# A change to a kernel

A Trainium2 kernel in Tile. Each change is traced through the code before it is run; then its result is given, and at the end why.

## The inputs

From the reference program:

~~~python
D_MODEL = 1024
BATCH = 1
SEQ = 2048
DEPTH = 1
N_MIXERS = 2
N_MEM = 256
MIX_WIDTH = D_MODEL
MEM_HEADS = 4
MEM_WIDTH = MIX_WIDTH // 4
MEM_HEAD_DIM = MEM_WIDTH // MEM_HEADS
MAIN_WIDTH = MIX_WIDTH - MEM_WIDTH
MLA_HEADS = 12
QK_NOPE = 64
QK_ROPE = 32
V_HEAD = MAIN_WIDTH // MLA_HEADS
Q_LORA = (3 * D_MODEL) // 8
KV_LORA = D_MODEL // 4
ROPE_THETA = 10000.0
Q_BLOCK = 128
FNET_GROUPS = 4
FNET_GROUP_DIM = MAIN_WIDTH // FNET_GROUPS
EPS = 1e-6
MLA_IN = Q_LORA + KV_LORA + QK_ROPE + MEM_WIDTH + MIX_WIDTH
FNET_IN = MAIN_WIDTH + MEM_WIDTH + MIX_WIDTH
kernel_name = "hybrid_mla_fnet_memory_encoder"
_drawn_inputs = setup_inputs
def setup_inputs(seed: int = 0) -> dict:
    key = jax.random.key(seed)
    ks = jax.random.split(key, 24)
    f32 = jnp.float32
    def w(k, shape, fan_in):
        return jax.random.normal(k, shape, f32) * (fan_in ** -0.5)
    def gain(k, n):
        return 1.0 + 0.02 * jax.random.normal(k, (n,), f32)
    x = jax.random.normal(ks[0], (BATCH, SEQ, D_MODEL), f32)
    mem = jax.random.normal(ks[1], (BATCH, N_MEM, D_MODEL), f32)
    offsets = jax.random.randint(ks[2], (BATCH, 1), 0, 1024, dtype=jnp.int32)
    positions = (jnp.arange(SEQ, dtype=jnp.int32)[None, :] + offsets).astype(jnp.int32)
    return {
        "x": x,
        "mem": mem,
        "positions": positions,
        "norm_g_l0": gain(ks[3], D_MODEL),
        "w_in_l0": w(ks[4], (D_MODEL, MLA_IN), D_MODEL),
        "q_norm_g_l0": gain(ks[5], Q_LORA),
        "kv_norm_g_l0": gain(ks[6], KV_LORA),
        "w_uq_l0": w(ks[7], (Q_LORA, MLA_HEADS * (QK_NOPE + QK_ROPE)), Q_LORA),
        "w_ukv_l0": w(ks[8], (KV_LORA, MLA_HEADS * (QK_NOPE + V_HEAD)), KV_LORA),
        "mem_norm_g_l0": gain(ks[9], D_MODEL),
        "w_mem_kv_l0": w(ks[10], (D_MODEL, 2 * MEM_WIDTH), D_MODEL),
        "w_out_l0": w(ks[11], (MIX_WIDTH, D_MODEL), MIX_WIDTH),
        "norm_g_l1": gain(ks[12], D_MODEL),
        "w_in_l1": w(ks[13], (D_MODEL, FNET_IN), D_MODEL),
        "w_fnet_l1": w(ks[14], (FNET_GROUPS, FNET_GROUP_DIM, FNET_GROUP_DIM), FNET_GROUP_DIM),
        "mem_norm_g_l1": gain(ks[15], D_MODEL),
        "w_mem_kv_l1": w(ks[16], (D_MODEL, 2 * MEM_WIDTH), D_MODEL),
        "w_out_l1": w(ks[17], (MIX_WIDTH, D_MODEL), MIX_WIDTH),
        "final_norm_g": gain(ks[18], D_MODEL),
    }
def setup_inputs(seed=0):
    import zlib
    import numpy as np
    out = dict(_drawn_inputs(seed))
    spreads = {}
    factors = {'norm_g_l0': 8.0,
     'q_norm_g_l0': 8.0,
     'kv_norm_g_l0': 8.0,
     'mem_norm_g_l0': 8.0,
     'final_norm_g': 2.903}
    for name, (base, spread) in spreads.items():
        noise = np.random.default_rng([zlib.crc32(name.encode()), seed]).standard_normal(out[name].shape)
        drawn = base * np.exp(spread * noise) if base else spread * noise
        out[name] = __import__('jax').numpy.asarray(drawn.astype(out[name].dtype))
    for name, factor in factors.items():
        out[name] = (out[name] * factor).astype(out[name].dtype)
    return out
~~~

## The kernel

This version passes the check below. Parts that the changes do not touch are left out, as marked.

~~~python
from contextlib import ExitStack
import concourse.bass as bass
import concourse.tile as tile
from concourse import mybir
from concourse.masks import make_identity
from concourse._compat import with_exitstack
F16 = mybir.dt.float16
F32 = mybir.dt.float32
BF16 = mybir.dt.bfloat16
I32 = mybir.dt.int32
AF = mybir.ActivationFunctionType
ALU = mybir.AluOpType
AX = mybir.AxisListType
PSUM = bass.MemoryType.PSUM
P = 128
SEQ = 2048
DM = 1024
NT = SEQ // P
NK = DM // P
NMEM = 256
HEADS = 12
NPAIR = HEADS // 2
NOPE = 64
ROPE = 32
QKD = NOPE + ROPE
VD = 64
MHEADS = 4
QL = 384
KVL = 256
QMEM = 256
NW1 = QL + KVL + ROPE + QMEM
HW1 = NW1 // 2
NPT = NT // 2
GATE = 1024
EPS = 1e-6
CH = 512
NCH = SEQ // CH
TPC = CH // P
WS = 64.0
IWS = 1.0 / WS
XS = 16.0
XW = 1.0 / (XS * WS)
BS = 1.0 / 16.0
WO_AT = [(40 + (8 + 8 * i) // 16, (8 + 8 * i) % 16, f, i) for i in range(8) for f in (0, 1)]
WO_AT += [(43 + (24 + 6 * i) // 16, (24 + 6 * i) % 16, f, i) for i in range(8) for f in (0, 2)]
LN16 = 2.772588722239781
SC_MLA = 1.0 / float(96.0 ** 0.5)
SC_MEM = 1.0 / 8.0
MROW = 64.0
INV_FREQ = [1.0, 0.5623413324356079, 0.3162277638912201, 0.17782793939113617,
# ... lines 51 to 53 left out
PI = 3.141592653589793
TWO_PI_PARTS = [6.28125, 0.0019354820251464844, -1.7484555314695172e-07]
MAGIC = 12582912.0
@with_exitstack
def kernel_body(ctx: ExitStack, tc: tile.TileContext, a, out: bass.AP):
# ... lines 59 to 63 left out
    sb = ctx.enter_context(tc.tile_pool(name="sb", bufs=1))
    ps = ctx.enter_context(tc.tile_pool(name="ps", bufs=1, space=PSUM))
    pin = [False]
    class Ordered:
        def __init__(self, eng):
            self.eng = eng
        def __getattr__(self, name):
            f = getattr(self.eng, name)
            def g(*args, **kw):
                ins = f(*args, **kw)
                if pin[0]:
                    tc.keep_in_program_order(ins)
                return ins
            return g
    vec, act, gps = Ordered(nc.vector), Ordered(nc.scalar), Ordered(nc.gpsimd)
    dram = ctx.enter_context(tc.tile_pool(name="dram", bufs=1, space=bass.MemoryType.DRAM))
    TAGS = {"B": 29, "V": 4, "W1": 9, "cn": 4, "st": 4, "sm": 2,
            "sc": 3, "m": 3, "pv": 2}
    cnt = [0]
    def T(tag, shape, dt):
        cnt[0] += 1
        return sb.tile(shape, dt, tag=tag, bufs=TAGS[tag], name=f"{tag}_{cnt[0]}")
    def PT(tag):
        cnt[0] += 1
        return ps.tile([P, 512], F32, tag=tag, bufs=TAGS[tag], name=f"ps_{tag}_{cnt[0]}")
    strict = [False]
    def mm(o, lhsT, rhs, start, stop):
        ins = nc.tensor.matmul(o, lhsT, rhs, start=start, stop=stop, skip_group_check=True)
        if strict[0]:
            tc.keep_in_program_order(ins)
        return ins
    def transpose(o, i):
        ins = nc.tensor.transpose(o, i, ident)
        if strict[0]:
            tc.keep_in_program_order(ins)
    def stt(o, i0, s, i1, op0, op1):
        vec.scalar_tensor_tensor(out=o, in0=i0, scalar=s, in1=i1, op0=op0, op1=op1)
    def tsc(o, i, s1, s2, op0, op1):
        vec.tensor_scalar(out=o, in0=i, scalar1=s1, scalar2=s2, op0=op0, op1=op1)
    def acopy(o, i, scale=1.0):
        act.activation(o, i, AF.Copy, scale=scale)
    def evac_hilo(hi, lo, p, scale=1.0):
        acopy(hi, p, scale)
        if scale == 1.0:
            vec.tensor_tensor(lo, p, hi, op=ALU.subtract)
        else:
            stt(lo, p, scale, hi, ALU.mult, ALU.subtract)
    mhalf = sb.tile([P, 2], F32, name="mhalf")
    gps.memset(mhalf, -0.5)
    warm = T("st", [P, 1], F32)
    act.activation(warm, mhalf[:, 0:1], AF.Sin)
    ident = sb.tile([P, P], F32, name="ident")
    make_identity(nc, ident)
    ident16 = sb.tile([P, P], F16, name="ident16")
    vec.tensor_copy(ident16, ident)
    ctab = sb.tile([P, NT, 16], F32, name="ctab")
    stab = sb.tile([P, NT, 16], F32, name="stab")
    cqT = sb.tile([P, 2, 3, SEQ], F16, tag="cq", bufs=1, name="cqT")
    ckvT = sb.tile([P, 2, 2, SEQ], F16, tag="ckv", bufs=1, name="ckvT")
    def load(o, i):
        tc.keep_in_program_order(nc.sync.dma_start(o, i))
    def rsqrt(v, r, t):
        gps.tensor_tensor(r, v, mhalf[:, 0:v.shape[-1]], op=ALU.pow)
        if v.shape[-1] == 1:
            stt(t, v, r, r, ALU.mult, ALU.mult)
        else:
            vec.tensor_tensor(t, r, r, op=ALU.mult)
            vec.tensor_tensor(t, t, v, op=ALU.mult)
        tsc(t, t, -0.5, 1.5, ALU.mult, ALU.add)
        vec.tensor_tensor(r, r, t, op=ALU.mult)
    def rms_rows(src, junk, n, scale=1.0):
        st = T("st", [P, 4], F32)
        act.activation(junk, src, AF.Square, scale=scale, accum_out=st[:, 0:1])
        tsc(st[:, 1:2], st[:, 0:1], 1.0 / n, EPS, ALU.mult, ALU.add)
        rsqrt(st[:, 1:2], st[:, 2:3], st[:, 3:4])
        return st[:, 2:3]
    def row_norm(xn):
        hT = T("B", [P, 2, NK, P], F16)
        r = rms_rows(xn, hT[:, 0].rearrange("p k t -> p (k t)").bitcast(BF16), DM)
        vec.tensor_scalar(out=xn, in0=xn, scalar1=r, scalar2=None, op0=ALU.mult)
        return hT
    def row_T(xn, hT, scale=1.0):
        for hf in range(2):
            pt = PT("m")
            for k in range(4):
                kk = hf * 4 + k
                transpose(pt[:, k * P:(k + 1) * P], xn[:, kk * P:(kk + 1) * P])
            p3 = pt.rearrange("p (k t) -> p k t", k=4)
            evac_hilo(hT[:, 0, hf * 4:hf * 4 + 4, :], hT[:, 1, hf * 4:hf * 4 + 4, :], p3, scale)
    def split_w(hi, lo, src, s=WS):
        acopy(hi, src, s)
        stt(lo, src, s, hi, ALU.mult, ALU.subtract)
    def rope(t1, t2, c, s, pa, pb, pc):
        gps.tensor_tensor(pa, t1, c, op=ALU.mult)
        gps.tensor_tensor(pb, t2, s, op=ALU.mult)
        gps.tensor_tensor(pc, t1, s, op=ALU.mult)
        gps.tensor_tensor(t1, pa, pb, op=ALU.subtract)
        gps.tensor_tensor(pa, t2, c, op=ALU.mult)
        gps.tensor_tensor(t2, pa, pc, op=ALU.add)
    gcol = sb.tile([P, 2 * NK], F32, name="gcol")
    nc.sync.dma_start(gcol, a["gcols"])
    junk = sb.tile([P, QL], BF16, name="junk")
    raws = {}
    W1r = {}
    def load_xT(t):
        raws[t] = T("B", [P, DM], F32)
        load(raws[t], a["xT"][t])
    def load_w1(k):
        W1r[k] = T("B", [P, NW1], F32)
        load(W1r[k], w_in[k * P:(k + 1) * P, 0:NW1])
    KORD = (0, 4, 1, 5, 2, 6, 3, 7)
    load_w1(0)
    load_xT(0)
    load_w1(4)
    load_xT(1)
    for k in KORD[2:]:
        load_w1(k)
    load_xT(2)
    load_xT(3)
    gc = T("cn", [P, QL + KVL], F32)
    load(gc[:, 0:QL], a["q_norm_g_l0"].partition_broadcast(P))
    load(gc[:, QL:QL + KVL], a["kv_norm_g_l0"].partition_broadcast(P))
    posi = T("cn", [P, 2 * NT], F32)
    load(posi[:, 0:NT].bitcast(I32), a["posT"])
    load(posi[:, NT:NT + 16], a["inv_freq"].partition_broadcast(P))
    gx = sb.tile([P, NK], F32, name="gx")
    vec.tensor_scalar(out=gx, in0=gcol[:, 0:NK], scalar1=XS, scalar2=None, op0=ALU.mult)
    vec.tensor_scalar(out=gcol, in0=gcol, scalar1=WS, scalar2=None, op0=ALU.mult)
    rt = sb.tile([P, NT, 3], F32, name="rt")
    def stats(t):
        xs = T("V", [P, DM], F32)
        load(xs, x[t * P:(t + 1) * P, :])
        r = rms_rows(xs, xs, DM)
        gps.tensor_scalar(out=rt[:, t, 0:1], in0=r, scalar1=XW, scalar2=None, op0=ALU.mult)
    def make_tables():
        w = T("cn", [P, 560], F32)
        fr = posi[:, NT:NT + 16]
        posc = w[:, 16:32]
        vec.tensor_copy(posc, posi[:, 0:NT].bitcast(I32))
        angf = w[:, 32:288]
        kf = w[:, 288:544]
        a3 = angf.rearrange("p (t f) -> p t f", t=NT)
        vec.tensor_tensor(a3, posc.unsqueeze(2).to_broadcast([P, NT, 16]),
                                fr.unsqueeze(1).to_broadcast([P, NT, 16]), op=ALU.mult)
        tsc(kf, angf, 1.0 / (2.0 * PI), MAGIC, ALU.mult, ALU.add)
        vec.tensor_scalar(out=kf, in0=kf, scalar1=-MAGIC, scalar2=None, op0=ALU.add)
        for c in TWO_PI_PARTS:
            stt(angf, kf, -c, angf, ALU.mult, ALU.add)
        tsc(angf, angf, PI, -PI, ALU.min, ALU.max)
        act.activation(stab.rearrange("p t f -> p (t f)"), angf, AF.Sin)
# ... lines 214 to 217 left out
    def hilo(dst, src, eng):
        acopy(dst[0], src)
        eng.tensor_tensor(dst[1], src, dst[0], op=ALU.subtract)
        return dst
    def gain(xr):
        x3 = xr.rearrange("p (k t) -> p k t", k=NK)
        vec.tensor_tensor(x3, x3, gx.unsqueeze(2).to_broadcast([P, NK, P]), op=ALU.mult)
    def scale(xr):
        acopy(xr, xr, XS)
    def x_steps(i, pre):
        o = ops[i] = {}
        H = DM // 2
        def sub(out, i0, i1, op=ALU.subtract):
            gps.tensor_tensor(out, i0, i1, op=op)
        def two(name, src, eng):
            w = T("W1", [P, 2, H], F16)
            o[name] = hilo((w[:, 0], w[:, 1]), src, eng)
        def first():
            x0, x1 = raws[2 * i], raws[2 * i + 1]
            pre(x0)
            pre(x1)
        hs = []
        def second():
            x0, x1 = raws.pop(2 * i), raws.pop(2 * i + 1)
            w = T("B", [P, 2, DM], F16)
            hilo((w[:, 0], w[:, 1]), x0, vec)
            o["A11"] = (w[:, 0, 0:H], w[:, 1, 0:H])
            o["A12"] = (w[:, 0, H:DM], w[:, 1, H:DM])
            hs.extend((x0[:, 0:H], x0[:, H:DM], x1[:, 0:H], x1[:, H:DM]))
            two("A22", hs[3], vec)
        def third():
            x0a, x0b, x1a, x1b = hs
            sub(x1b, x1a, x1b, ALU.add)
            sub(x1a, x1a, x0a)
            sub(x0a, x0a, x1b)
            two("S2", x0a, vec)
            sub(x0b, x0b, x0a, ALU.add)
            two("S3", x1a, gps)
            two("S1", x1b, gps)
            two("S4", x0b, gps)
        return [first, second, third]
    def prod_mm(ps_, i, an, wn, start, stop, blk, cols=None, js=range(4), fill=None):
        hi, lo = ops[i][an]
        for j in js:
# ... lines 262 to 265 left out
            if cols is None:
                o = ps_[:, 0:wh.shape[-1]]
            else:
                o, wh, wl = ps_[:, cols], wh[:, cols], wl[:, cols]
            mm(o, lo[:, js_], wh, start and j == 0, False)
# ... lines 271 to 274 left out
    def w1(name, j, hl):
        return W1b[(name, j)][:, hl, :]
    def w1_row(k):
        t = T("B", [P, 2, 2, HW1], F16)
        r2 = W1r[k].rearrange("p (b c) -> p b c", b=2)
        acopy(t[:, :, 0], r2, gcol[:, k:k + 1])
        stt(t[:, :, 1], r2, gcol[:, k:k + 1], t[:, :, 0], ALU.mult, ALU.subtract)
        for b in range(2):
            W1b[("B%d%d" % (1 + k // 4, 1 + b), k % 4)] = t[:, b]
    def w1_split(name, j, dst, src, eng):
        W1b[(name, j)] = dst
        hilo((dst[:, 0], dst[:, 1]), src, eng)
    w1h, w1t = {}, {}
    def w1_sum(n, j):
        g, gg = gcol[:, j:j + 1], gcol[:, j + 4:j + 5]
        if n == 0:
            r1, r2 = W1r[j], W1r[j + 4]
            w1h[j] = (r1[:, 0:HW1], r1[:, HW1:NW1], r2[:, 0:HW1], r2[:, HW1:NW1])
            w1t[j] = T("B", [P, 2, 2, HW1], F16)
        b11, b12, b21, b22 = w1h[j]
        if n == 0:
            gps.tensor_tensor(b11, b12, b11, op=ALU.subtract)
            acopy(b22, b22, gg)
        elif n == 1:
            stt(b12, b12, g, b22, ALU.mult, ALU.subtract)
            stt(b22, b11, g, b22, ALU.mult, ALU.subtract)
            acopy(w1t[j][:, 0, 0], b22)
        elif n == 2:
            W1b[("T2", j)] = d = w1t[j][:, 0]
            vec.tensor_tensor(d[:, 1], b22, d[:, 0], op=ALU.subtract)
        elif n == 3:
            if j % 2 == 0:
                w1t["T3"] = T("B", [P, 2, 2, HW1], F16)
            w1_split("T3", j, w1t["T3"][:, j % 2], b12, vec)
        elif n == 4:
            d = W1b[("T1", j)] = w1t[j][:, 1]
            acopy(d[:, 0], b11, g)
            stt(d[:, 1], b11, g, d[:, 0], ALU.mult, ALU.subtract)
        else:
            stt(b21, b21, gg, b22, ALU.mult, ALU.add)
            w1_split("T4", j, W1b[("B12", j)], b21, gps)
    A = {}
    def a_tile(c, j):
        if (c, j) not in A:
            A[(c, j)] = T("B", [P, TPC, 256], F32)
        return A[(c, j)]
    rows = {}
    H1 = HW1
    CR = NW1 - QMEM - HW1
    def qrow(t):
        return a_tile(t // TPC, 3)[:, t % TPC, :]
    def c11(i, X):
        acopy(rows[2 * i][:, 0:H1], X[:, 0:H1])
    def c_right(t, Z):
        r = rows[t]
        vec.tensor_tensor(r[:, H1:H1 + CR], r[:, H1:H1 + CR], Z[:, 0:CR], op=ALU.add)
        vec.tensor_tensor(qrow(t), r[:, H1 + CR:NW1], Z[:, CR:H1], op=ALU.add)
    def c21(i, Y):
        r = rows[2 * i + 1]
        vec.tensor_tensor(r[:, 0:H1], r[:, 0:H1], Y[:, 0:H1], op=ALU.add)
    def p1(i, X):
        rows[2 * i] = T("B", [P, NW1], F32)
        rows[2 * i + 1] = T("B", [P, NW1], F32)
        acopy(rows[2 * i + 1][:, 0:H1], X[:, 0:H1])
    def u_(i, t, Y):
        vec.tensor_tensor(rows[t][:, H1:NW1], Y[:, 0:H1], rows[2 * i + 1][:, 0:H1], op=ALU.add)
    krT = [None]
    def post_a(t):
        r = rows[t]
        st = T("st", [P, 8], F32)
        act.activation(junk, r[:, 0:QL], AF.Square, scale=rt[:, t, 0:1], accum_out=st[:, 0:1])
        act.activation(junk[:, 0:KVL], r[:, QL:QL + KVL], AF.Square, scale=rt[:, t, 0:1], accum_out=st[:, 1:2])
        tsc(st[:, 2:3], st[:, 0:1], 1.0 / QL, EPS, ALU.mult, ALU.add)
        tsc(st[:, 3:4], st[:, 1:2], 1.0 / KVL, EPS, ALU.mult, ALU.add)
        rsqrt(st[:, 2:4], st[:, 4:6], st[:, 6:8])
        vec.tensor_scalar(out=st[:, 4:6], in0=st[:, 4:6], scalar1=rt[:, t, 0:1], scalar2=None, op0=ALU.mult)
        stt(r[:, 0:QL], r[:, 0:QL], st[:, 4:5], gc[:, 0:QL], ALU.mult, ALU.mult)
        stt(r[:, QL:QL + KVL], r[:, QL:QL + KVL], st[:, 5:6], gc[:, QL:QL + KVL], ALU.mult, ALU.mult)
        kr = r[:, QL + KVL:QL + KVL + ROPE]
        acopy(kr, kr, rt[:, t, 0:1])
        sm = T("sm", [P, 3, 16], F32)
        rope(kr[:, 0:16], kr[:, 16:32], ctab[:, t, :], stab[:, t, :], sm[:, 0], sm[:, 1], sm[:, 2])
    def post_b(t):
        cn = rows.pop(t)
        kr = cn[:, QL + KVL:QL + KVL + ROPE]
        p1 = PT("m")
        for j in range(3):
            transpose(p1[:, j * P:(j + 1) * P], cn[:, j * P:(j + 1) * P])
        p2 = PT("m")
        for j in range(2):
            transpose(p2[:, j * P:(j + 1) * P], cn[:, QL + j * P:QL + (j + 1) * P])
        transpose(p2[0:ROPE, 2 * P:3 * P], kr)
        sl = slice(t * P, (t + 1) * P)
        evac_hilo(cqT[:, 0, :, sl], cqT[:, 1, :, sl], p1[:, 0:QL].rearrange("p (j t) -> p j t", j=3))
        evac_hilo(ckvT[:, 0, :, sl], ckvT[:, 1, :, sl], p2[:, 0:KVL].rearrange("p (j t) -> p j t", j=2))
        khi, klo = krT
        evac_hilo(khi[NOPE:QKD, sl], klo[NOPE:QKD, sl], p2[0:ROPE, 2 * P:3 * P])
# ... lines 372 to 375 left out
    def load_mem(m):
        memT[m] = T("B", [P, DM], F32)
        load(memT[m], mem[m * P:(m + 1) * P, :])
    def mem_T(m):
        xn = memT[m]
        memT[m] = row_norm(xn)
        row_T(xn, memT[m])
    def load_wmem(h, q):
        wf = T("V", [P, 4, QMEM], F32)
        src = a["w_mem_kv_l0"][q * 512:(q + 1) * 512, h * QMEM:(h + 1) * QMEM]
        load(wf, src.rearrange("(k p) c -> p k c", p=P))
        wt = T("B", [P, 4, 2, QMEM], F16)
        for i in range(4):
            kk = NK + q * 4 + i
            split_w(wt[:, i, 0], wt[:, i, 1], wf[:, i, :], gcol[:, kk:kk + 1])
        wms.setdefault(h, []).append(wt)
    def wsl(k, h, hl, lo, n):
        return wms[h][k // 4][:, k % 4, hl, lo:lo + n]
    def mem_acc(h, q):
# ... lines 395 to 402 left out
        for k in range(q * 4, q * 4 + 4):
            for m in range(2):
                mT = memT[m]
                for i in range(2):
# ... lines 407 to 411 left out
                    elif i == 0:
# ... lines 413 to 415 left out
                        st = k == 0
                    else:
                        continue
                    for n, (l, r) in enumerate(terms):
                        mm(o, l, r, st and n == 0, k == NK - 1 and n == 2)
        if q == 1:
            for i in range(2):
                if h == 0:
                    for j in range(2):
                        evac_hilo(kmem[0][0:NOPE, i, j, 0, :], kmem[0][0:NOPE, i, j, 1, :],
                                  pp[i][j * 64:(j + 1) * 64, 0:NMEM], IWS)
                else:
                    p3 = pp[i][:, 0:QMEM].rearrange("p (h d) -> p h d", h=MHEADS)
                    evac_hilo(vmem[0][:, i, :, VD:2 * VD], vmem[0][:, i, :, 0:VD], p3, IWS)
    class Group:
        pass
    def max_steps(g):
# ... lines 433 to 436 left out
        def part(qt, kb):
            def f():
                if g.mcol is None:
                    g.mcol = T("st", [P, TPC, nkb], F32)
                pm = PT("m")
                mm(pm[:, 0:w], g.qhi[0:g.kd, qt * P:(qt + 1) * P], g.khi(kb * w, w), True, True)
                vec.tensor_reduce(g.mcol[:, qt, kb:kb + 1], pm[:, 0:w], axis=AX.X, op=ALU.max)
            return f
        def fin():
            mr = T("st", [P, TPC], F32)
            if nkb > 1:
                vec.tensor_reduce(mr, g.mcol, axis=AX.X, op=ALU.max)
            else:
                vec.tensor_copy(mr, g.mcol.rearrange("p a b -> p (a b)"))
            mh = T("st", [P, TPC], F16)
            tsc(mh, mr, 1.0 / MROW, -LN16 / (g.scale * MROW), ALU.mult, ALU.add)
            pr = PT("m")
            for qt in range(TPC):
                mm(pr[g.dim:g.dim + 1, qt * P:(qt + 1) * P], mh[:, qt:qt + 1], ident16, qt == 0, qt == TPC - 1)
            acopy(g.qhi[g.dim:g.dim + 1, :], pr[g.dim:g.dim + 1, :])
# ... lines 457 to 462 left out
    def scores(g, u):
# ... lines 464 to 466 left out
        kh1 = g.khi(u * P, P, g.dim + 1 - g.kd)
        mm(s, kl, g.qhi[0:g.kd, :], True, False)
        mm(s, kh, g.qlo[0:g.kd, :], False, False)
        mm(s, kh1, g.qhi[0:g.dim + 1, :], False, True)
        phl, pf = g.alloc()
        if pf is None:
            pf = s
        cast = g.last and u % 2 == 0
        if not cast:
            act.activation(phl[:, 0, :], s, AF.Exp, scale=g.scale)
        act.activation(pf, s, AF.Exp, scale=g.scale)
        if cast:
            vec.tensor_copy(phl[:, 0, :], pf)
        eng = gps if (g.pool_every and ucount[0] % g.pool_every == 0) else vec
        ucount[0] += 1
        eng.tensor_tensor(phl[:, 1, :], pf, phl[:, 0, :], op=ALU.subtract)
        g.p[u] = phl
    def pv(g, u):
        if u == 0:
            g.pv = [PT(g.pvtag), PT(g.pvtag)]
        phl = g.p.pop(u)
        last = u == g.nkeys // P - 1
        vl, vh = g.v(u)
        W = 2 * VD + 1
        for qt in range(TPC):
            o = g.pv[qt // 2]
            b = (qt % 2) * W
            mm(o[:, b:b + W], phl[:, 0, qt * P:(qt + 1) * P], vl, u == 0 and qt % 2 == 0, False)
            mm(o[:, b + VD:b + W], phl[:, 1, qt * P:(qt + 1) * P], vh, False, last)
    def norm_pair(o3):
        sm = T("sm", [P, 2, VD], F32)
        rc = T("st", [P, 2, 1], F32)
        acopy(sm, o3[:, :, 0:VD])
        vec.reciprocal(rc, o3[:, :, 2 * VD:2 * VD + 1])
        vec.tensor_tensor(sm, o3[:, :, VD:2 * VD], sm, op=ALU.add)
        return [(j, sm[:, j, :], rc[:, j, :]) for j in range(2)]
    def evac(g):
        W = 2 * VD + 1
        for i in range(2):
            o3 = g.pv[i][:, 0:2 * W].rearrange("p (q w) -> p q w", q=2)
            at = a_tile(g.c, g.col // 256)
            for j, sm, r in norm_pair(o3):
                vec.tensor_scalar(out=at[:, i * 2 + j, g.col % 256:g.col % 256 + VD], in0=sm, scalar1=r,
                                        scalar2=None, op0=ALU.mult)
    LAG = 3
    class Stream:
        def __init__(self):
            self.pending = []
        def unit(self, g, u):
            scores(g, u)
            self.pending.append((g, u))
            if len(self.pending) > LAG:
                self.pop()
        def pop(self):
            g, u = self.pending.pop(0)
            pv(g, u)
            if u == g.nkeys // P - 1:
                evac(g)
        def flush(self):
            while self.pending:
                self.pop()
# ... lines 528 to 530 left out
    def mem_steps(t):
        st = {}
        W = 2 * VD + 1
        def qm():
            q = st["q"] = T("W1", [NOPE + 1, MHEADS, 2, P], F16)
            qn = T("cn", [P, QMEM], F32)
            acopy(qn, qrow(t), rt[:, t, 0:1])
            pt = PT("m")
            for i in range(2):
                transpose(pt[:, i * P:(i + 1) * P], qn[:, i * P:(i + 1) * P])
            for j in range(2):
                evac_hilo(q[0:NOPE, j::2, 0, :], q[0:NOPE, j::2, 1, :],
                          pt[j * 64:(j + 1) * 64, 0:2 * P].rearrange("p (i t) -> p i t", i=2))
        def kt(h, hl, o, n, e=0):
            return kmem[0][0:NOPE + e, h // 2, h % 2, hl, o:o + n]
        def mx():
            mc = T("st", [P, MHEADS], F32)
            for i in range(2):
                pm = PT("m")
                for j in range(2):
                    h = 2 * i + j
                    mm(pm[:, j * NMEM:(j + 1) * NMEM], st["q"][0:NOPE, h, 0, :], kt(h, 0, 0, NMEM), j == 0, True)
                vec.tensor_reduce(mc[:, 2 * i:2 * i + 2], pm.rearrange("p (j k) -> p j k", j=2),
                                        axis=AX.X, op=ALU.max)
            mh = T("st", [P, MHEADS], F16)
            tsc(mh, mc, 1.0 / MROW, -LN16 / (SC_MEM * MROW), ALU.mult, ALU.add)
            st["mh"] = mh
        def fin():
            pr = PT("m")
            for h in range(MHEADS):
                mm(pr[NOPE:NOPE + 1, h * P:(h + 1) * P], st["mh"][:, h:h + 1], ident16, h == 0, h == MHEADS - 1)
            acopy(st["q"][NOPE:NOPE + 1, :, 0, :], pr[NOPE:NOPE + 1, :].rearrange("p (h t) -> p h t", h=MHEADS))
        def sc():
# ... lines 564 to 566 left out
            for u in range(2):
                s = PT(mtag[0])
                for h in range(MHEADS):
                    o = s[:, h * P:(h + 1) * P]
                    mm(o, kt(h, 1, u * P, P), q[0:NOPE, h, 0, :], h == 0, False)
                    mm(o, kt(h, 0, u * P, P), q[0:NOPE, h, 1, :], False, False)
                    mm(o, kt(h, 0, u * P, P, 1), q[:, h, 0, :], False, True)
                ph = mtile[0][:, u]
                act.activation(ph[:, 0, :], s, AF.Exp, scale=SC_MEM)
                act.activation(s, s, AF.Exp, scale=SC_MEM)
                vec.tensor_tensor(ph[:, 1, :], s, ph[:, 0, :], op=ALU.subtract)
        def pvs():
# ... lines 579 to 595 left out
    def mla_alloc():
        if not upool:
            upool.extend(T("B", [P, 1024], F32) for _ in range(4))
        tl = upool[uidx[0] % 4]
        uidx[0] += 1
        return tl[:, 0:512].bitcast(F16).rearrange("p (a b) -> p a b", a=2), tl[:, 512:1024]
# ... lines 602 to 606 left out
    def load_wp(p):
        su = T("cn", [P, 3, 2 * QKD], F32)
        nc.sync.dma_start(su, a["wuq"][p].rearrange("(k p) c -> p k c", p=P))
        sk = T("cn", [P, 2, 2 * P], F32)
        nc.sync.dma_start(sk, a["wukv"][p].rearrange("(k p) c -> p k c", p=P))
        Ws[p] = (su, sk)
    def prep_w(p):
        if p not in Ws:
            load_wp(p)
        su, sk = Ws.pop(p)
        wu = T("W1", [P, 2, 3, 2 * QKD], F16)
        split_w(wu[:, 0], wu[:, 1], su)
        wk = T("W1", [P, 2, 2, 2 * P], F16)
        split_w(wk[:, 0], wk[:, 1], sk)
        Wp[p] = (wu, wk)
    def alloc_k(p):
        Kt[p] = [[T("B", [P, SEQ], F16) for _ in range(2)] if p or hd else list(krT) for hd in range(2)]
        for hd in range(2):
            gps.memset(Kt[p][hd][0][QKD:QKD + 1, :], -MROW)
        if p:
            copy_kr(p)
    def copy_kr(p):
        for hd in range(2):
            for new, old in zip(Kt[p][hd], krT):
                if new is not old:
                    nc.sync.dma_start(new[NOPE:QKD, :], old[NOPE:QKD, :])
        krT[:] = Kt[p][0]
    def alloc_v(p):
        Vt[p] = [T("V", [P, NT, 2 * VD + 1], F16) for _ in range(2)]
        for hd in range(2):
            gps.memset(Vt[p][hd][:, :, 2 * VD:2 * VD + 1], 1.0 / BS)
    def prep_k(p, c):
        wk = Wp[p][1]
        pk = PT("m")
        sl = slice(c * CH, (c + 1) * CH)
        for k in range(2):
            whi = wk[:, 0, k, 0:P]
            wlo = wk[:, 1, k, 0:P]
            mm(pk, wlo, ckvT[:, 0, k, sl], k == 0, False)
            mm(pk, whi, ckvT[:, 1, k, sl], False, False)
            mm(pk, whi, ckvT[:, 0, k, sl], False, k == 1)
        for hd in range(2):
            hi, lo = Kt[p][hd]
            evac_hilo(hi[0:NOPE, sl], lo[0:NOPE, sl], pk[hd * 64:(hd + 1) * 64, :], IWS)
# ... lines 651 to 667 left out
    def prep_q_steps(p, c):
        hold = {}
        sl = slice(c * CH, (c + 1) * CH)
        NP = 2 * NOPE
        RP = 2 * ROPE
        def rope_nat():
            wu = Wp[p][0]
            pq = PT("m")
            for i in range(TPC):
                ts_ = slice((c * TPC + i) * P, (c * TPC + i + 1) * P)
                o = pq[:, i * RP:(i + 1) * RP]
                for k in range(3):
                    mm(o, cqT[:, 1, k, ts_], wu[:, 0, k, NP:], k == 0 and i == 0, False)
                    mm(o, cqT[:, 0, k, ts_], wu[:, 1, k, NP:], False, False)
                    mm(o, cqT[:, 0, k, ts_], wu[:, 0, k, NP:], False, k == 2)
            W = TPC * RP
            qn = T("cn", [P, W + 3 * P], F32)
            acopy(qn[:, 0:W], pq[:, 0:W], IWS)
            q4 = qn[:, 0:W].rearrange("p (t h d) -> p t h d", t=TPC, h=2)
            pa, pb, pc = [qn[:, W + n * P:W + (n + 1) * P].rearrange("p (t h f) -> p t h f", t=TPC, h=2)
                          for n in range(3)]
            t0 = c * TPC
            cs = ctab[:, t0:t0 + TPC, :].unsqueeze(2).to_broadcast([P, TPC, 2, 16])
            sn = stab[:, t0:t0 + TPC, :].unsqueeze(2).to_broadcast([P, TPC, 2, 16])
            rope(q4[:, :, :, 0:16], q4[:, :, :, 16:32], cs, sn, pa, pb, pc)
            hold["q"] = qn
        def nope():
            wu = Wp[p][0]
            pq = PT("m")
            for k in range(3):
                mm(pq, wu[:, 1, k, 0:NP], cqT[:, 0, k, sl], k == 0, False)
                mm(pq, wu[:, 0, k, 0:NP], cqT[:, 1, k, sl], False, False)
                mm(pq, wu[:, 0, k, 0:NP], cqT[:, 0, k, sl], False, k == 2)
            for hd in range(2):
                qt = T("W1", [QKD + 1, 2, CH], F16)
                evac_hilo(qt[0:NOPE, 0, :], qt[0:NOPE, 1, :], pq[hd * NOPE:(hd + 1) * NOPE, :], IWS)
                Qt[(p, hd, c)] = qt
        def tr():
            pq = PT("m")
            for i in range(TPC):
                transpose(pq[0:RP, i * P:(i + 1) * P], hold["q"][:, i * RP:(i + 1) * RP])
            for hd in range(2):
                qt = Qt[(p, hd, c)]
                evac_hilo(qt[NOPE:QKD, 0, :], qt[NOPE:QKD, 1, :], pq[hd * ROPE:(hd + 1) * ROPE, :])
        return [rope_nat, nope, tr]
    def mla_group(p, hd, c):
        g = Group()
        g.kd = QKD
        g.c, g.col = c, (p * 2 + hd) * VD
        g.nkeys, g.dim, g.scale = SEQ, QKD, SC_MLA
        hi, lo = Kt[p][hd]
        g.khi = lambda o, n, e=0: hi[0:QKD + e, o:o + n]
# ... lines 720 to 723 left out
        g.p = {}
        g.pool_every = 1 if (p, hd, c) == (0, 0, 0) else 3
        g.last = (p, hd, c) == (NPAIR - 1, 1, NCH - 1)
        g.pvtag, g.sctag = "pv", "sc"
# ... lines 728 to 732 left out
    def fill():
        point[0] += 1
        if hq and (hq[0][0] <= point[0] or not fq):
            hq.pop(0)[1]()
        elif fq:
            f = fq.pop(0)
            if f is not None:
                f()
    def first_pair():
        C = [[PT("pv"), PT("pv")], [PT("m"), PT("m")]]
        hl = []
        def x_hl(t):
            xr = raws.pop(t)
            w = T("B", [P, 2, DM], F16)
            acopy(w[:, 0], xr, XS)
            stt(w[:, 1], xr, XS, w[:, 0], ALU.mult, ALU.subtract)
            hl.append(w)
        def part(k, t):
            for n in range(2):
                o = C[t][n][:, 0:HW1]
                name, j = "B%d%d" % (1 + k // 4, 1 + n), k % 4
                wh, wl = w1(name, j, 0), w1(name, j, 1)
                xs = slice(k * P, (k + 1) * P)
                mm(o, hl[t][:, 0, xs], wh, k == KORD[0], False)
                mm(o, hl[t][:, 1, xs], wh, False, False)
                mm(o, hl[t][:, 0, xs], wl, False, k == KORD[-1])
        xs = x_steps(1, scale)
        w1_row(KORD[0])
        x_hl(0)
        part(KORD[0], 0)
        w1_row(KORD[1])
        part(KORD[1], 0)
        x_hl(1)
        part(KORD[0], 1)
        part(KORD[1], 1)
        def row(k):
            w1_row(k)
            for t in range(2):
                part(k, t)
        row(1)
        row(5)
        row(2)
        w1_sum(0, 0)
        row(6)
        w1_sum(1, 0)
        w1_sum(0, 1)
        xs[0]()
        row(3)
        w1_sum(2, 0)
        w1_sum(1, 1)
        row(7)
        w1_sum(0, 2)
        xs[1]()
        w1_sum(2, 1)
        w1_sum(1, 2)
        w1_sum(0, 3)
        xs[2]()
        w1_sum(2, 2)
        w1_sum(1, 3)
        w1_sum(2, 3)
        def evac():
            for t in range(2):
                rows[t] = T("B", [P, NW1], F32)
                acopy(rows[t][:, 0:H1], C[t][0][:, 0:H1])
                acopy(rows[t][:, H1:H1 + CR], C[t][1][:, 0:CR])
                acopy(qrow(t), C[t][1][:, CR:H1])
        return evac
    def pair(i, hooks={}):
        X, Y, Z = PT("sc"), PT("sc"), PT("sc")
        t0, t1 = 2 * i, 2 * i + 1
        for n, (ps_, an, wn, st, sp, after) in enumerate((
                (X, "A11", "B11", True, False, lambda: p1(i, X)),
                (Y, "S2", "T2", True, False, lambda: u_(i, t0, Y)),
                (X, "A12", "B21", False, True, lambda: c11(i, X)),
                (Y, "S3", "T3", False, False, lambda: u_(i, t1, Y)),
                (Z, "S1", "T1", True, False, lambda: c_right(t1, Z)),
                (Y, "A22", "T4", False, True, lambda: c21(i, Y)),
                (Z, "S4", "B22", False, True, lambda: c_right(t0, Z)))):
            prod_mm(ps_, i, an, wn, st, sp, w1, fill=fill)
            after()
            for f in hooks.get(n, ()):
                f()
    first = {}
    def first_max():
        first["g"] = mla_group(0, 0, 0)
        fq.extend(max_steps(first["g"]))
    pin[0] = True
    evac0 = first_pair()
    sums = lambda n: [lambda j=j: w1_sum(n, j) for j in range(4)]
    pair(1, {0: [evac0] + sums(3), 1: sums(4) + [lambda: stats(0), lambda: stats(1)], 2: sums(5),
             3: [make_tables, lambda: (load_xT(4), load_xT(5))]})
    pin[0] = False
    stats(2)
    stats(3)
    for s in x_steps(2, scale):
        s()
    load_xT(6)
    load_xT(7)
    def mem_prep():
        for m in range(2):
            fq.extend([lambda m=m: load_mem(m), None, None, lambda m=m: mem_T(m)])
        for h in range(2):
            for q in range(2):
                fq.extend([lambda h=h, q=q: load_wmem(h, q), None, lambda h=h, q=q: mem_acc(h, q)])
    mwave = []
    for t in range(NT):
        mwave.extend([(5 * t + 3 * n, t, n) for n in range(5)])
    mwave.sort()
    mst = {}
    def mem_upto(t):
        while mwave and mwave[0][1] <= t:
            _, u, n = mwave.pop(0)
            fq.append(lambda u=u, n=n: mst.setdefault(u, mem_steps(u) if u not in mst else None)[n]())
    for i in range(NPT):
        strict[0] = i > 1
        if i > 1:
            pair(i)
        strict[0] = False
        for t in (2 * i + 1, 2 * i):
            if t + 4 < NT:
                stats(t + 4)
            post_a(t)
            hq.append((point[0] + (9 if t % 2 else 13), lambda t=t: post_b(t)))
        if 1 < i < NPT - 1:
            for s in x_steps(i + 1, scale):
                s()
            if i + 2 < NPT:
                load_xT(2 * i + 4)
                load_xT(2 * i + 5)
        if i == 0:
            mem_prep()
        if i > 0:
            mem_upto(2 * i - 1)
    strict[0] = True
    load_wp(0)
    mem_upto(NT - 1)
    rest = [lambda: (prep_w(0), alloc_k(0))] + [lambda c=c: prep_k(0, c) for c in range(2)] + prep_q_steps(0, 0)
    rest += [lambda: copy_kr(0), lambda: prep_k(0, 2), lambda: prep_k(0, 3), lambda: alloc_v(0)]
    rest += [lambda c=c: prep_v(0, c) for c in range(NCH)]
    rest += [first_max]
    for n, f in enumerate(rest):
        fq.insert(min(2 + 2 * n, len(fq)), f)
    while hq or fq:
        fill()
    mems = []
    mtag[0] = "m"
    strict[0] = False
    order = [(p, hd, c) for p in range(NPAIR) for c in range(NCH) for hd in range(2)]
    cur = first["g"]
    wot = []
    wob = {}
    wo_in = w_in[:, NW1:NW1 + GATE]
    raw = {}
    def load_wo(i):
        j, n = i // 2, i % 2
        r = []
        for b in range(2):
            t = T("cn", [P, 2, 256], F32)
            rows = wo_in[(j + 4 * b) * P:(j + 4 * b + 1) * P, :].rearrange("p (b c) -> p b c", b=2)
            nc.sync.dma_start(t, rows[:, :, n * 256:(n + 1) * 256])
            r.append(t)
        raw[i] = r
    def wo_hilo(hi, lo, src, eng):
        if eng is nc.scalar:
            tc.keep_in_program_order(act.activation(hi, src, AF.Copy, scale=WS))
            acopy(src, src, WS)
            gps.tensor_tensor(lo, src, hi, op=ALU.subtract)
            return
        else:
            tc.keep_in_program_order(eng.tensor_scalar(out=hi, in0=src, scalar1=WS, scalar2=None, op0=ALU.mult))
        stt(lo, src, WS, hi, ALU.mult, ALU.subtract)
    def wo_diff(i):
        j, n = i // 2, i % 2
        r1, r2 = raw.pop(i)
        if not wot:
            wot.extend(T("B", [P, 2, 2, 512], F16) for _ in range(4))
            wob["t"] = sb.tile([P, 4, 2, 2, 512], F16, tag="ckv", bufs=1, name="wob_t")
# ... lines 910 to 917 left out
    def wo_base(i):
        j, n = i // 2, i % 2
        r1, r2 = raw.pop(i)
        if "b" not in wob:
            wob["b"] = sb.tile([P, 4, 2, 3, 512], F16, tag="cq", bufs=1, name="wob_b")
        w = wob["b"]
        nsl = slice(n * 256, (n + 1) * 256)
        wo_hilo(w[:, j, 0, 0, nsl], w[:, j, 1, 0, nsl], r1[:, 0], gps)
        wo_hilo(w[:, j, 0, 1:3, nsl], w[:, j, 1, 1:3, nsl], r2, gps)
    def wo(name, k, hl):
        if name in ("T1", "T3"):
            return wot[k][:, hl, ("T1", "T3").index(name), :]
        if name in ("T4", "T2"):
            return wob["t"][:, k, hl, ("T4", "T2").index(name), :]
        return wob["b"][:, k, hl, ("B11", "B21", "B22").index(name), :]
    for gi, (p, hd, c) in enumerate(order):
        slots = [[] for _ in range(16)]
        j = gi % 8
        if hd == 0:
            np_, nc_ = (p, c + 1) if c < NCH - 1 else (p + 1, 0)
            if p == NPAIR - 1 and c:
                np_, nc_ = p, c + 2
# ... lines 940 to 959 left out
        if gi == len(order) - 1:
            slots[3].append(lambda: (load_xT(0), load_xT(1)))
            for u, s in zip((7, 9, 11), x_steps(0, gain)):
                slots[u].append(s)
        if gi + 1 < len(order):
            hold = {}
            def mk(n, key):
                def f():
                    if "g" not in hold:
                        hold["g"] = mla_group(*key)
                        hold["s"] = max_steps(hold["g"])
                    hold["s"][n]()
                return f
            for n in range(16):
                slots[(n * 13) // 16 if True else n].append(mk(n, order[gi + 1]))
            slots[14].append(mk(16, order[gi + 1]))
        for u in range(16):
# ... lines 977 to 984 left out
    scr = {n: dram.tile([P, 4, 2, w, 512], F16, name="scr_" + n) for n, w in (("t", 2), ("b", 3))}
    vo_in = a["w_out_l0"]
    def vo_load(i):
        j, n = i // 2, i % 2
        r = T("B", [P, 4, 256], F32)
        for b in range(2):
            src = vo_in[(j + 4 * b) * P:(j + 4 * b + 1) * P, :].rearrange("p (b c) -> p b c", b=2)
            nc.sync.dma_start(r[:, 2 * b:2 * b + 2], src[:, :, n * 256:(n + 1) * 256])
        return r
    def vo_hilo(hi, lo, src):
        acopy(hi, src, WS)
        stt(lo, src, WS, hi, ALU.mult, ALU.subtract)
# ... lines 997 to 1012 left out
    def vo_base(i):
        j, n = i // 2, i % 2
        nsl = slice(n * 256, (n + 1) * 256)
        r = vo_load(i)
        s = T("B", [P, 2, 3, 256], F16)
        vo_hilo(s[:, 0, 0], s[:, 1, 0], r[:, 0])
        vo_hilo(s[:, 0, 1:3], s[:, 1, 1:3], r[:, 2:4])
        for hl in range(2):
            nc.sync.dma_start(scr["b"][:, j, hl, :, nsl], s[:, hl])
    def vo_base_load():
        vb["b"] = [T("B", [P, 2, 2, 512], F16) for _ in range(4)]
        vb["c"] = [T("B", [P, 2, 2, 512], F16) for _ in range(2)]
        for j in range(4):
            nc.sync.dma_start(vb["b"][j], scr["b"][:, j, :, 0:2, :])
            nc.sync.dma_start(vb["c"][j // 2][:, j % 2], scr["b"][:, j, :, 2, :])
    def vo_diff_load():
        vb["t"] = sb.tile([P, 4, 2, 2, 512], F16, tag="ckv", bufs=1, name="vob_t")
        for j in range(4):
            nc.sync.dma_start(vb["t"][:, j], scr["t"][:, j])
    def vo(name, k, hl):
        if name in ("T1", "T3"):
            return wv[k][:, hl, ("T1", "T3").index(name), :]
        if name in ("T4", "T2"):
            return vb["t"][:, k, hl, ("T4", "T2").index(name), :]
        if name == "B22":
            return vb["c"][k // 2][:, k % 2, hl, :]
        return vb["b"][k][:, hl, ("B11", "B21").index(name), :]
    def silu(src, t, h):
        tmp = T("B", [P, 2, 512], F32)
        th, e = tmp[:, 0], tmp[:, 1]
        act.activation(th, src, AF.Tanh, scale=rt[:, t, 1:2])
        act.activation(e, src, AF.Relu, scale=rt[:, t, 2:3])
        act.activation(th, th, AF.Abs)
        act.activation(e, e, AF.Exp, scale=-1.0)
        stt(e, src, rt[:, t, 1:2], e, ALU.mult, ALU.mult)
        stt(e, th, 1.0, e, ALU.add, ALU.mult)
        for q in range(2):
            at = A[(t // TPC, 2 * h + q)][:, t % TPC, :]
            gps.tensor_tensor(at, at, e[:, q * 256:(q + 1) * 256], op=ALU.mult)
    def add(o, i0, i1):
        vec.tensor_tensor(o, i0, i1, op=ALU.add)
    def gate_pair(i):
        t0, t1 = 2 * i, 2 * i + 1
        X, Y, Z = PT("sc"), PT("sc"), PT("sc")
        run = lambda ps_, an, wn, st, sp: prod_mm(ps_, i, an, wn, st, sp, wo, fill=fill)
        q1, u2, u3 = [T("cn", [P, 512], F32) for _ in range(3)]
        run(X, "A11", "B11", True, False)
        acopy(q1, X)
        run(Z, "S1", "T1", True, False)
        run(Y, "S2", "T2", True, False)
        add(u2, Y, q1)
        run(Y, "S3", "T3", False, False)
        add(u3, Y, q1)
        add(u3, u3, Z)
        silu(u3, t1, 1)
        run(Y, "A22", "T4", False, True)
        add(q1, q1, Y)
        silu(q1, t1, 0)
        run(X, "A12", "B21", False, True)
        silu(X, t0, 0)
        run(Z, "S4", "B22", False, True)
        add(u2, u2, Z)
        silu(u2, t0, 1)
    for i, c in ((1, 0.5), (2, -1.0)):
        vec.tensor_scalar(out=rt[:, :, i:i + 1], in0=rt[:, :, 0:1], scalar1=c, scalar2=None, op0=ALU.mult)
    held = {}
    def branch_T(i):
        o = {}
        g1, g2 = 2 * i, 2 * i + 1
        def tr(t, h):
            pt = PT("m")
            for k in range(4):
                at = A[(t // TPC, 2 * h + k // 2)][:, t % TPC, (k % 2) * P:(k % 2 + 1) * P]
                transpose(pt[:, k * P:(k + 1) * P], at)
            return pt
        def put(name, p, dst, eng):
            o[name] = hilo((dst[:, 0:4 * P], dst[:, 4 * P:8 * P]), p, eng)
        def comb(x0, x1, op, out=None):
            t = out if out is not None else T("cn", [P, 512], F32)
            vec.tensor_tensor(t, x0, x1, op=op)
            return t
# ... lines 1094 to 1108 left out
        def rest():
            a12 = tr(g1, 1)
            put("A12", a12, half[:, 1], vec)
            s4 = comb(a12, s2, ALU.subtract)
            put("S4", s4, T("W1", [P, 8 * P], F16), gps)
        return rest
    strict[0] = True
    for i in range(NPT):
        if i + 1 < NPT:
            load_xT(2 * i + 2)
            load_xT(2 * i + 3)
        for n in range(3):
            k = 3 * i + n
            if k < 8:
                fq.append(lambda k=k: vo_diff(k))
            elif k < 16:
                fq.append(lambda k=k: vo_base(k - 8))
        if i == NPT - 1:
            vo_base_load()
        if i + 1 < NPT:
            for s in x_steps(i + 1, gain):
                s()
        if i == NPT - 1:
            fq.extend([None] * 16)
            fq.append(lambda: vo_diff_load())
# ... lines 1134 to 1136 left out
    SC = IWS / BS
    chain = [None]
    def prod(ps_, i, an, wn, start, stop, cols=None):
        args = (ps_, i, an, wn, start, stop, vo, cols)
        if chain[0] is None or start:
            chain[0] = prod_mm(*args)
        else:
            with tc.issue_after(chain[0].ins):
                chain[0] = prod_mm(*args)
    yt = sb.tile([P, 5, DM], F32, tag="cq", bufs=1, name="yt")
    gf = yt[:, 4]
    nc.scalar.dma_start(gf, a["final_norm_g"].partition_broadcast(P))
    L, R = slice(0, 512), slice(512, DM)
    def finish(t, y, junk):
        r = rms_rows(y, junk, DM)
        stt(y, y, r, gf, ALU.mult, ALU.mult)
        nc.sync.dma_start(outf[t * P:(t + 1) * P, :], y)
    for i in range(NT // 2):
        strict[0] = i > 0
        t0, t1 = 2 * i, 2 * i + 1
        last = i == NT // 2 - 1
        y0, y1 = yt[:, (i % 2) * 2], yt[:, (i % 2) * 2 + 1]
        nc.sync.dma_start(y0, x[t0 * P:(t0 + 1) * P, :])
# ... lines 1160 to 1162 left out
        X, Y, Z = PT("pv" if i else "sc"), PT("sc"), PT("sc")
        prod(X, i, "A11", "B11", True, False)
        acopy(p1, X, SC)
        gps.tensor_tensor(y1[:, L], y1[:, L], p1, op=ALU.add)
        prod(Y, i, "S2", "T2", True, False)
        stt(u2, Y, SC, p1, ALU.mult, ALU.add)
        gps.tensor_tensor(y0[:, R], y0[:, R], u2, op=ALU.add)
        prod(X, i, "A12", "B21", False, True)
        stt(y0[:, L], X, SC, y0[:, L], ALU.mult, ALU.add)
        prod(Y, i, "S3", "T3", False, False)
        stt(u3, Y, SC, p1, ALU.mult, ALU.add)
        gps.tensor_tensor(y1[:, R], y1[:, R], u3, op=ALU.add)
        if not last:
            rest = branch_T(i + 1)
        prod(Z, i, "S1", "T1", True, last)
        stt(y1[:, R], Z, SC, y1[:, R], ALU.mult, ALU.add)
        if last:
# ... lines 1180 to 1192 left out
    def square(y, junk, cs, n):
        act.activation(junk[:, cs], y[:, cs], AF.Square, accum_out=sq[:, n:n + 1])
    def rstd(n0, n1):
        st = T("st", [P, 4], F32)
        vec.tensor_reduce(st[:, 0:1], sq[:, n0:n1], axis=AX.X, op=ALU.add)
        tsc(st[:, 1:2], st[:, 0:1], 1.0 / DM, EPS, ALU.mult, ALU.add)
        rsqrt(st[:, 1:2], st[:, 2:3], st[:, 3:4])
        return st[:, 2:3]
# ... lines 1201 to 1208 left out
    for n in range(2):
        cs = slice(n * 256, (n + 1) * 256)
        ys = slice(512 + n * 256, 512 + (n + 1) * 256)
        Z = PT("pv" if n else "sc")
# ... lines 1213 to 1217 left out
    vec.tensor_scalar(out=yg[:, L], in0=yg[:, L], scalar1=r0, scalar2=None, op0=ALU.mult)
# ... lines 1219 to 1221 left out
_INS = ["x", "mem", "w_in_l0", "q_norm_g_l0", "kv_norm_g_l0", "w_mem_kv_l0", "w_out_l0", "final_norm_g"]
def kernel(**inputs):
# ... lines 1224 to 1229 left out
    def put(name, a):
        a = _np.ascontiguousarray(a)
        arrays[f"in_{name}_dram"] = a
        aps[name] = nc.dram_tensor(f"in_{name}_dram", a.shape, mybir.dt.from_np(a.dtype),
                                   kind="ExternalInput").ap()
# ... lines 1235 to 1247 left out
    out = nc.dram_tensor("out_0_dram", (1, SEQ, DM), F32, kind="ExternalOutput").ap()
# ... lines 1249 to 1253 left out
~~~

## The check

Each version is built for the chip and then run in the instruction-level simulator with its race detector on. The run must end, and the outputs must be finite and agree with the reference within bounds. A version can fail by a data race, a semaphore race, a deadlock, NaN or inf, wrong values, a read of memory that it has not written, or a refusal by the build. The simulator fills memory that was never written with NaN and refuses most reads of bytes that still belong to an earlier tile. Tile gives a tile its slot at its first write; tiles of one tag take their slots in the order in which the code first writes them, while other ready work may be reordered; a deadlock over slots is found when the kernel is built. The race detector takes semaphore waits and drains, with what follows from them, as order. Queue order serves between TensorE's matmuls and transposes, except in the row-tile case below; on another engine it does not order a compute instruction's write after an earlier compute instruction's read, whatever the distance. It also counts as data races, when nothing orders them, two engines on one PSUM bank and 32-partition quadrant, reads included; two matmuls from different row tiles of one tiling mode into one bank and quadrant; and two Pool instructions in which different Q7 cores both read or both write the same 16 partitions, the cores being counted from each operand's start partition. A wait on an engine's compute instruction covers its earlier compute instructions. Most reads of SBUF or PSUM bytes last written under another tensor's name are refused, padding included.

## Change 1, to the kernel above

~~~diff
--- before.py
+++ after.py
@@ -176,10 +176,12 @@
     load_xT(0)
     load_w1(4)
     load_xT(1)
-    for k in KORD[2:]:
+    for k in KORD[2:6]:
         load_w1(k)
     load_xT(2)
     load_xT(3)
+    for k in KORD[6:]:
+        load_w1(k)
     gc = T("cn", [P, QL + KVL], F32)
     load(gc[:, 0:QL], a["q_norm_g_l0"].partition_broadcast(P))
     load(gc[:, QL:QL + KVL], a["kv_norm_g_l0"].partition_broadcast(P))
@@ -305,7 +307,7 @@
         elif n == 3:
             if j % 2 == 0:
                 w1t["T3"] = T("B", [P, 2, 2, HW1], F16)
-            w1_split("T3", j, w1t["T3"][:, j % 2], b12, vec)
+            w1_split("T3", j, w1t["T3"][:, j % 2], b12, vec if j % 2 else gps)
         elif n == 4:
             d = W1b[("T1", j)] = w1t[j][:, 1]
             acopy(d[:, 0], b11, g)
@@ -774,19 +776,19 @@
         row(2)
         w1_sum(0, 0)
         row(6)
+        xs[0]()
         w1_sum(1, 0)
         w1_sum(0, 1)
-        xs[0]()
+        xs[1]()
         row(3)
         w1_sum(2, 0)
+        row(7)
         w1_sum(1, 1)
-        row(7)
         w1_sum(0, 2)
-        xs[1]()
+        xs[2]()
         w1_sum(2, 1)
         w1_sum(1, 2)
         w1_sum(0, 3)
-        xs[2]()
         w1_sum(2, 2)
         w1_sum(1, 3)
         w1_sum(2, 3)
@@ -819,15 +821,14 @@
     pin[0] = True
     evac0 = first_pair()
     sums = lambda n: [lambda j=j: w1_sum(n, j) for j in range(4)]
-    pair(1, {0: [evac0] + sums(3), 1: sums(4) + [lambda: stats(0), lambda: stats(1)], 2: sums(5),
-             3: [make_tables, lambda: (load_xT(4), load_xT(5))]})
-    pin[0] = False
-    stats(2)
-    stats(3)
-    for s in x_steps(2, scale):
-        s()
-    load_xT(6)
-    load_xT(7)
+    def unpin():
+        pin[0] = False
+    load_xT(4)
+    load_xT(5)
+    xs = x_steps(2, scale)
+    pair(1, {0: [evac0] + sums(3), 1: sums(4), 2: sums(5) + [unpin, lambda: stats(0), lambda: stats(1)],
+             3: [make_tables, xs[0], xs[1]], 4: [lambda: stats(2), lambda: stats(3)], 5: [xs[2]],
+             6: [lambda: (load_xT(6), load_xT(7))]})
     def mem_prep():
         for m in range(2):
             fq.extend([lambda m=m: load_mem(m), None, None, lambda m=m: mem_T(m)])
@@ -846,24 +847,20 @@
     for i in range(NPT):
         strict[0] = i > 1
         if i > 1:
-            pair(i)
-        strict[0] = False
+            hooks = {}
+            if i + 1 < NPT:
+                xs = x_steps(i + 1, scale)
+                hooks = {1: [xs[0]], 2: [xs[1]], 3: [xs[2]], 5: [lambda t=t: stats(t) for t in (2 * i + 2, 2 * i + 3)]}
+            if i + 2 < NPT:
+                hooks[4] = [lambda: (load_xT(2 * i + 4), load_xT(2 * i + 5))]
+            pair(i, hooks)
         for t in (2 * i + 1, 2 * i):
-            if t + 4 < NT:
-                stats(t + 4)
             post_a(t)
             hq.append((point[0] + (9 if t % 2 else 13), lambda t=t: post_b(t)))
-        if 1 < i < NPT - 1:
-            for s in x_steps(i + 1, scale):
-                s()
-            if i + 2 < NPT:
-                load_xT(2 * i + 4)
-                load_xT(2 * i + 5)
         if i == 0:
             mem_prep()
         if i > 0:
             mem_upto(2 * i - 1)
-    strict[0] = True
     load_wp(0)
     mem_upto(NT - 1)
     rest = [lambda: (prep_w(0), alloc_k(0))] + [lambda c=c: prep_k(0, c) for c in range(2)] + prep_q_steps(0, 0)
~~~

### Trace

1. The diff, hunk by hunk.
 - Load order: `load_xT(2)` and `load_xT(3)` move ahead of the last two `load_w1`. All are tag "B", and all sit on the pinned sync loads.
 - `w1_sum` n == 3: the low-half subtract goes to gps for even j.
 - `first_pair`: `xs[0..2]`, `row(7)` and `w1_sum(1, 1)` are permuted.
 - Before `pair(1, ...)`: `load_xT(4)`, `load_xT(5)` and `x_steps(2, scale)` move up. `stats` and the steps become hooks 2 to 5, `load_xT(6)` and `load_xT(7)` hook 6, and `unpin` runs in hook 2, after `sums(5)` and before `stats(0)`.
 - Loop: x_steps, stats and loads become hooks of `pair(i)`. Both `strict[0] = False` and the later `strict[0] = True` go.

2. Load order. Is any raw tile read before its load? KORD[2:6] is 1, 5, 2, 6, and KORD[6:] is 3, 7. `row(3)` and `row(7)` come after all loads in the code, and Tile tracks the write of `W1r[k]`. The total stays at eight W1r and four raws, all tag "B". Closed by `load(W1r[k], ...)`, which still precedes every `w1_row(k)`.

3. Engine change. For j = 0 and 2, gps computes `dst[1] = b12 - dst[0]`. Operands: b12 is F32 in a W1r tile, dst is F16 in the T3 tile. All are SBUF on 128 partitions, with no PSUM operand, so the rule of the Trainium skill (PSUM — Partial Sum Buffer) that GpSimd cannot touch PSUM is kept. Every operand starts at partition 0, so each Q7 core meets its own 16 partitions. Legal.

4. `first_pair` permutation. `xs[0]` scales raws 2 and 3 in place; `xs[1]` pops them and writes one "B" tile `w` plus A22; `xs[2]` consumes `hs`. The three stay in order. `w1_sum(1, 1)` still follows `w1_sum(0, 1)`, and `w1_sum(2, 1)` follows both. `w1_sum(0, 0)` needs `row(0)` and `row(4)`, both done. For j = 3 it needs rows 3 and 7, which precede `w1_sum(0, 3)`. In `w1_sum(0, 2)`, rows 2 and 6 are earlier. No `w1_row` takes a value from an already altered W1r. Closed.

5. Slots of tag "B" (29), at the end of `first_pair`. Tiles written so far:
 - W1r: 8.
 - raws 0 to 3: 4.
 - `w1_row` tiles: 8.
 - `hl`: 2.
 - `w1t[j]`: 4.
 - `w` of `x_steps(1)`: 1.

 The sum is 27. Those that can be free by then are raws 0 and 1 (after `x_hl`), raws 2 and 3 (after `xs[2]`) and both `hl` (after the last `part`). That is 6 free and 21 held. Is any of the 21 really dead? The `w1_row` tiles hold B11/B12 or B21/B22; every later pair reads these tiles, the B12 half once T4 is written over it. `w1t` holds T2 and T1. `w` holds A11 and A12, and A12 is read in product 2 of `pair(1)`. The first-half W1r, r1, is read as `b11` in n == 4. The second-half one, r2, is read as `b21` and `b22` in n == 5. None is dead.

6. Next first writes, in code order, after the change:
 - `load_xT(4)`, `load_xT(5)`: 23.
 - Product 0 of `pair(1)`, then `p1`: rows[2] and rows[3]. Row 3 is written at once by `acopy(rows[2 * i + 1]...)`. Row 2 is first written by `u_` in product 1 (`rows[t][:, H1:NW1]`, t = 2), so it may come later than this point.
 - Hook 0, `evac0`: rows[0], then `qrow(0)`, which is `a_tile(0, 3)`, a "B" tile kept in A, then rows[1].
 - `sums(3)`: T3 tiles at j = 0 and j = 2.

 A count that gives row 2 a slot at its `T(...)` call would be wrong, since the slot comes at the first write. The count by first write is: 23; rows[3] 24; rows[0] 25; A(0,3) 26; rows[1] 27; T3 for j = 0 28; T3 for j = 2 29. It fits exactly, 29 of 29.

7. The next first write of tag "B" is then rows[2], at `after()` of product 1: `u_(1, 2, Y)`, a `vec.tensor_tensor` into `rows[2][:, H1:NW1]`. It would be the 30th live tile. What can be freed before it? `sums(4)` is in hook 1, and hooks run after `after()`:
 `after()` then `for f in hooks.get(n, ()): f()`.
 So `u_` stands before `sums(4)` in vec order. Freeing an r1 needs the n == 4 step of that j: `acopy(d[:, 0], b11, g)` on act and `stt(d[:, 1], b11, g, d[:, 0], ...)` on vec. pin is still True, because `unpin` is only in hook 2, so that `stt` is held behind `u_` on vec. `u_` waits for a slot that only a later vec instruction frees.

8. Can another holder go first?
 - xT4 and xT5: their first reader is `xs[0]`, a hook of product 3. The readers that end their life are in `xs[2]`, hook 5, which writes W1 tiles after `xs[1]` writes a new "B" tile `w`. That `w` comes after rows[2] in tag order, so these cannot release earlier.
 - r2 tiles: `sums(5)` in hook 2, `stt(b21, ...)` pinned on vec behind `u_`.
 - `w` of `x_steps(1)`: A12 is read in product 2 by TensorE, and A11 in product 0. Matmuls are not pinned here, since strict is False. Product 2 is X with A12 and B21, already prepared by `w1_row`. X is the tile of product 0 and needs no evacuation first, as `c11` comes after. With no data dependency on Y, TensorE work of product 2 could be issued before `u_`. Y's product 1 does not wait either, so TensorE can finish products 0, 1 and 2 while vec stands at `u_`, and that frees `w`. One slot returns and rows[2] gets it.

 So the bound of step 7 is relieved, and its claim that only a later vec instruction frees a slot is corrected.

9. Does product 2 truly not hang on vec or act? It reads `w`, complete before the pair, and the `w1_row` tiles of k = 4 to 7. T4 is written over B12 by `w1_sum(5)`, not over B21. Lines of `prod_mm` are left out; its printed `mm` reads only these. `c11(1, X)` is the first write of `rows[2][:, 0:H1]` only by region, after `u_`. So 30 tiles minus `w` gives 29, at the limit again.

10. Onward from 29. Hook 1, `sums(4)`: no "B" tile, and it frees four r1, giving 25. Hook 2, `sums(5)`: it frees four r2, giving 21. Hook 3, `xs[1]`: a new `w`, 22. Later pairs: `w1_row` 8, `w1t` 4, T3 2, A tiles, the two `krT` tiles, four rows (six in `pair(2)`), `w`, two or four raws. `load_xT` in hook 4 follows `xs[2]` in hook 3, so two raws are released first. Mem tiles are queued through `fq` as before, but now the steps and loads for later pairs fall between them. Their total depends on `mem_acc` and `pvs`, partly left out.

11. Is step 6's order safe at T3 for j = 2? It takes slot 29 only if `hl` and raws 2 and 3 are released. Both have all readers earlier in pinned order or on TensorE without a wait on new "B" tiles. Yes. The margin in `pair(1)` is therefore zero and rests on product 2 being issued ahead of `u_`. Does the scheduler give that? Other ready work may be reordered, and these matmuls are ready. The fills inside product 1 and 2 find `fq` empty at this time, since `mem_prep` comes later.

12. Tag W1 (9): `ops[1]` has A22, S2, S3, S1, S4, which is 5. `xs[1]` adds one and `xs[2]` four, making 10. By hook 5 S2, S3 and S1 are read out, so at most 7. In `pair(i)`, `xs[2]` sits at hook 3: S2 and S3 are released, 8 at most. Tag V (4): each `stats` takes one and ends at once. `rt[:, t]` is written by `stats(2i+2)` in the pair before `post_a` reads it, and `stats(0)`, `stats(1)` precede `post_a(1)`. Closed.

13. strict and raws. `strict[0]` stays True from i = 2. For i = 7 it is True at `load_wp(0)`, as the removed line set it. `post_a` has no `mm`, and `mem_upto` only appends. `x_steps(3)` is created in `pair(2)` and reads raws 6 and 7, loaded in hook 6 of `pair(1)`. `pair(6)` makes `x_steps(7)` from raws 14 and 15, loaded in hook 4 of `pair(5)`. Lambdas in hooks 4 and 5 run inside the same trip, so i is right.

14. Weighing. Values, operand rules and write-before-read all close. The riskiest new access is the early `load_xT(4)`/`load_xT(5)`, which fills tag "B" so that rows[2] is the 30th live tile. The printed line that relieves it is product 2, `(X, "A12", "B21", False, True, ...)`, unpinned and ready. If product 2 were held behind `u_` there, the build would find a deadlock; that is the fault to fear. The forecast is a pass, with the slot deadlock as the main alternative.

Verdict before the run: it passes the check (chance of passing: 60 in 100).

### Result

The version read memory that it had not written, or went out of bounds.

~~~text
RuntimeError: Attempt to read data for sbuf tensor rt_114 (id: 31) accessed memory that's uninitialized
~~~

## Trying a fix

The message reports a read of `rt_114`, the tensor `rt`, whose bytes were never written. Column 0 of `rt[:, t]` is written only by `stats(t)`. Before the change, the trip i = 0 ran `stats(t + 4)`, hence `stats(5)` and `stats(4)`. After it, `pair(1, ...)` runs `stats` of 0 to 3, and `pair(i, hooks)` runs `stats(2 * i + 2)` and `stats(2 * i + 3)` from i = 2 on, hence 6 to 15. The diff removes `stats(t + 4)` and leaves out 4 and 5. In the trip i = 2, `post_a(5)` and `post_a(4)` read `rt[:, 5, 0:1]` and `rt[:, 4, 0:1]` as activation scales. Step 12 claimed the coverage from the general formula, which fails there. A repair must run both before `post_a(5)`. Hook 6 of `pair(1, ...)` fits, being past `unpin` and in the pair where the new scheme would place them.

~~~diff
--- before.py
+++ after.py
@@ -829,5 +829,5 @@
     pair(1, {0: [evac0] + sums(3), 1: sums(4), 2: sums(5) + [unpin, lambda: stats(0), lambda: stats(1)],
              3: [make_tables, xs[0], xs[1]], 4: [lambda: stats(2), lambda: stats(3)], 5: [xs[2]],
-             6: [lambda: (load_xT(6), load_xT(7))]})
+             6: [lambda: (stats(4), stats(5)), lambda: (load_xT(6), load_xT(7))]})
     def mem_prep():
         for m in range(2):
~~~

With the patch `stats` runs once for each of 0 to 15, always before the `post_a` of its row. The new calls write only tags "V" and "st". Each "V" tile ends with its own statistics, so four slots suffice, and tag "B" gains no tile. The earlier version already got through the build, so a new slot deadlock is unlikely. What remains is a race or another unwritten read that the early stop hid, and a shift in scheduling by the two added groups. Chance of passing: 84 in 100.

The patched version passed the check.

The run confirms that giving tiles 4 and 5 their statistics in hook 6 ends the unwritten read, and no second fault shows; the patched version was not run on a chip. It cures the fault and gives up no part of the change. Calling both at i = 0 before `post_a`, as the old line did, would also write them in time. The forecast's "write only tags "V" and "st"" is false: `stats` also writes `rt[:, t, 0:1]`, which has neither tag. Its "A repair must run both before `post_a(5)`" is too strict: `stats(5)` must come before `post_a(5)`, but `stats(4)` only before `post_a(4)`, which follows it.

## Why change 1 failed

The deciding rule, from the stated check, is that a byte must be written before it is read. Before the change the removed `if t + 4 < NT:` with its `stats(t + 4)`, which called `stats(5)` and `stats(4)` in the trip i = 0, protected these columns. A chip would be harmed too (not run): it would scale rows of tiles 4 and 5 by whatever SBUF held.

The trace in hindsight. Step 12 went wrong: "`rt[:, t]` is written by `stats(2i+2)` in the pair before `post_a` reads it". It joined stats(0) and stats(1) to a general formula without listing the indices, and the formula has no trip i = 1. Step 1 noted that stats moved into hooks but not that two calls were lost, and step 14 repeated that write-before-read closes. Step 12 also gave "8 at most" for tag W1 in `pair(i)` without the tiles `q` that `qm` in `mem_steps` takes from the same tag; the patched run shows no fault from it. Step 8 erred in saying that X "needs no evacuation first": `p1` copies `X[:, 0:H1]` into `rows[3]` after product 0, and product 2, which adds into X, must wait for that copy. The copy does not wait for `u_`, so the way out that step 8 found still stands.

The slot deadlock that steps 7 and 14 feared did not occur: the failing version was built and reached the simulator, and the patched version, with the same tag "B" order up to rows[2], passed.

To carry over. When per-tile calls with an offset such as `stats(t + 4)` move into hooks that exist only for some trips, list every index written before and after and compare it with every index read, the first trips above all.
